# A change to a kernel

A Trainium2 kernel in raw Bass. Each change is traced through the code before it is run; then its result is given, and at the end why.

## The inputs

From the reference program:

~~~python
D_MODEL = 1024
BATCH = 1
SEQ = 256
DEPTH = 1
GRID_W = 64
CTX_LEN = 256
N_HEADS = 8
HEAD_DIM = 128
D_GDN = N_HEADS * HEAD_DIM
CONV_K = 5
GDN_CHUNK = 64
SGU_GROUPS = 8
SGU_GROUP_DIM = 128
D_SGU = SGU_GROUPS * SGU_GROUP_DIM
SGU_CHUNK = 128
ROWS_PER_CHUNK = SGU_CHUNK // GRID_W
N_EXPERT_GROUPS = 4
EXPERTS_PER_GROUP = 8
N_EXPERTS = N_EXPERT_GROUPS * EXPERTS_PER_GROUP
TOP_K = 2
D_EXPERT = 256
N_MOD = 6
EPS = 1e-6
COL_BETA = 3 * D_GDN
COL_A = COL_BETA + 2 * N_HEADS
COL_Z = COL_A + 2 * N_HEADS
COL_U = COL_Z + D_GDN
COL_V = COL_U + D_SGU
COL_GATE = COL_V + D_SGU
D_IN = COL_GATE + 2 * D_MODEL
DEPTH_2 = 2
N_AB = (DEPTH_2 + 1) // 2
N_C = DEPTH_2 // 2
A_HEADS = 8
A_KV_HEADS = 2
A_HEAD_DIM = 64
A_WIDTH = A_HEADS * A_HEAD_DIM
A_KV_WIDTH = A_KV_HEADS * A_HEAD_DIM
WINDOW = 128
Q_BLOCK = WINDOW
ROPE_BASE = 10000.0
B_WIDTH = D_MODEL // 2
CONV_W = 3
AB_IN_WIDTH = 2 * A_WIDTH + 2 * A_KV_WIDTH + 4 * B_WIDTH
AB_OUT_WIDTH = A_WIDTH + B_WIDTH
C_HEADS = 8
def setup_inputs(seed=0):
    out = dict(first_inputs(seed))
    for name, value in second_inputs(seed + 1).items():
        if name != "x":
            out[name + "_2"] = value
    return out
def setup_inputs(seed=0):
    import zlib
    import numpy as np
    out = dict(_drawn_inputs(seed))
    spreads = {}
    factors = {'ctx': 3.47,
     'c_ctx': 4.837,
     'gdn_norm_g': 3.363,
     'sgu_ln_g': 3.5,
     'sgu_ln_b': 8.0,
     'sgu_b': 3.494,
     'router_group_b': 45.946,
     'router_expert_b': 16.329,
     'ctx_2': 6.731,
     'b_ada_2': 3.404,
     'sink_ab_2': 64.0,
     'gnorm_c_2': 142.631}
    for name, (base, spread) in spreads.items():
        noise = np.random.default_rng([zlib.crc32(name.encode()), seed]).standard_normal(out[name].shape)
        drawn = base * np.exp(spread * noise) if base else spread * noise
        out[name] = __import__('jax').numpy.asarray(drawn.astype(out[name].dtype))
    for name, factor in factors.items():
        out[name] = (out[name] * factor).astype(out[name].dtype)
    return out
~~~

## The kernel

This version passes the check below. Parts that the changes do not touch are left out, as marked.

~~~python
import math
from contextlib import ExitStack
import numpy as np
import concourse.bass as bass
import concourse.mybir as mybir
F32 = mybir.dt.float32
I32 = mybir.dt.int32
ALU = mybir.AluOpType
ACT = mybir.ActivationFunctionType
AX = mybir.AxisListType
P = 128
D = 1024
KT = D // P
L = 256
TT = L // P
H = 8
PANEL = 512
HALF = PANEL // 2
RING = 3
CONV_K = 5
# ... lines 21 to 27 left out
PER_GROUP = 8
# ... lines 29 to 34 left out
EXTRA = 16
SLOTS = MAIN + EXTRA * WIN
ROUTER = GROUPS + N_EXPERTS
A_HEADS, A_DIM = 8, 64
# ... lines 39 to 45 left out
    parts, at = {}, 0
# ... lines 47 to 78 left out
    first = (d % (2 * half)) < half
# ... lines 80 to 101 left out
        self.panels = []
        self.issued = 0
        self.taken = 0
    def slot(self, n):
        return self.ring[:, n % RING]
# ... lines 107 to 113 left out
    def free(self, eng, n):
        eng.drain().then_inc(self.used[n % RING], 1)
    def load(self, sp, n):
        for src, dst in self.panels[n](self.slot(n)):
            sp.dma_start(dst, src).then_inc(self.loaded[n % RING], 16)
    def arrive(self, n):
        parts = sum(len(self.panels[m](self.slot(m))) for m in range(n % RING, n + 1, RING))
        return self.loaded[n % RING], 16 * parts
def build(nc, w, out, const_dram):
    _, parts, (small, ffn_end) = shape_constants()
    with ExitStack() as whole:
        def sem(name):
            return whole.enter_context(nc.semaphore(name))
        def sb(scope, name, shape, dt=F32):
            return scope.enter_context(nc.sbuf_tensor(name, shape, dt))
        def stage_sems(scope, prefix):
# ... lines 130 to 134 left out
            def make(what):
                held.append(nc.alloc_semaphore(prefix + what))
                return held[-1]
            return make
        ps = whole.enter_context(nc.psum_tensor("ps", [P, 8, 512], F32))
# ... lines 140 to 150 left out
        stream = Stream(ring, [sem(f"panel_loaded{i}") for i in range(RING)], [sem(f"panel_used{i}") for i in range(RING)])
        add = stream.panels.append
        def add_cols(src, cols, width=PANEL):
            add(lambda slot: [(src[:, :, cols:cols + width], slot[:, :, 0:width])])
        ktp = lambda a: a.rearrange("(kt p) n -> p kt n", p=P)
# ... lines 156 to 179 left out
        ab_in = []
        w_ab, w_ab_out = ktp(w["w_in_ab_2"][0]), w["w_out_ab_2"][0]
        def add_pieces(src, pieces):
            add(lambda slot: [(src[:, :, c:c + n], slot[:, :, at:at + n]) for at, c, n in pieces])
        for i in range(7):
            ab_in.append(len(stream.panels))
            if i == 1:
# ... lines 187 to 194 stand in the diff
        AB_OUT = len(stream.panels)
        half_rows = lambda g: w_ab_out[g * D // 4:(g + 1) * D // 4].rearrange("(kt p) n -> p kt n", p=P // 2)
        for i in range(2):
            cols = slice(i * PANEL, (i + 1) * PANEL)
            add(lambda slot, cols=cols: [(half_rows(g)[:, :, cols], slot[g * P // 2:(g + 1) * P // 2, 0:KT // 2]) for g in range(KV_HEADS)]
                + [(ktp(w_ab_out[D // 2:])[:, :, cols], slot[:, KT // 2:])])
# ... lines 201 to 219 stand in the diff
                count[0] += 1
                ins.then_inc(done, 1)
                eng.wait_ge(done, count[0])
# ... lines 223 to 225 left out
            sem = stage_sems(scope, prefix + "_")
# ... lines 227 to 266 left out
        def transpose_in(pe, bank, src, n, name=None):
            for i in range(n):
                ins = pe.transpose(ps[:, bank, i * P:(i + 1) * P], src(i), ident)
            return ins
# ... lines 271 to 273 left out
        with ExitStack() as first:
# ... lines 275 to 285 left out
            with ExitStack() as scope:
# ... lines 287 to 299 left out
                turned, moved_a, moved_v, b_turned, b_moved = (ssem(n) for n in ("turned", "moved_a", "moved_v", "b_turned", "b_moved"))
# ... lines 301 to 303 left out
                BLKS = PANEL // P
# ... lines 305 to 384 left out
                    def _(pool):
                        pool.memset(cpad[:, :, :], 0.0).then_inc(padded, 1)
                        pool.memset(eps[:, 0:1], EPS)
                        pool.memset(eps[:, 1:2], LN_EPS)
# ... lines 389 to 422 left out
            with ExitStack() as scope:
# ... lines 424 to 426 left out
                taps = sb(scope, "taps", [P, 24, CONV_K])
                xpad = sb(scope, "xpad", [P, 3, 2, L + CONV_K - 1])
                conv = sb(scope, "conv", [P, 3, 2, L])
# ... lines 430 to 439 left out
                turned, moved_a, moved_v = ssem("turned"), ssem("moved_a"), ssem("moved_v")
                conv_step, row_set, spread = ssem("conv_step"), ssem("row_set"), ssem("spread")
                N_TILES = 24
                BANKS = 4
# ... lines 444 to 454 left out
                    def _(sp):
                        sp.dma_start(taps_row[:, :], w["conv_w"][0]).then_inc(loaded, 16)
                        sp.dma_start(wba[:, :, :], w_in[:, :, COL_BA:COL_Z]).then_inc(loaded, 16)
                        sp.dma_start(rows[:, 0], row_bcast(w["a_log"][0].rearrange("a b -> (a b)"))).then_inc(loaded, 16)
                        sp.dma_start(rows[:, 1], row_bcast(w["dt_bias"][0].rearrange("a b -> (a b)"))).then_inc(loaded, 16)
                        stream.issue(sp, zuvg[0] + 1)
                    @block.gpsimd
                    def _(pool):
                        pool.memset(xpad[:, :, :, :], 0.0).then_inc(pad_zero, 1)
                        pool.memset(pick_row[:, :], 0.0).then_inc(row_set, 1)
                        pool.wait_ge(row_set, 1)
                        pool.memset(pick_row[:, 2 * H - 1:2 * H], 1.0).then_inc(row_set, 1)
# ... lines 467 to 606 left out
                    def _(pe):
                        for i in range(16):
                            src, t, half = (vT, kT)[i // 8], i % 8 // 2, i % 2
                            if i >= 4:
                                pe.wait_ge(moved_v if i % 2 else moved_a, (i - 4) // 2 + 1)
                            transpose_in(pe, i % 4, lambda m: src[:, 4 * half + m, t * P:(t + 1) * P], 4).then_inc(turned, 1)
# ... lines 613 to 616 left out
                    def _(act):
                        for i in range(0, 16, 2):
                            act.wait_ge(turned, i + 1)
                            move(act.copy, i).then_inc(moved_a, 1)
                    @block.vector
                    def _(dve):
                        for i in range(1, 16, 2):
                            dve.wait_ge(turned, i + 1)
                            move(dve.tensor_copy, i).then_inc(moved_v, 1)
            proj_in.close()
            with ExitStack() as scope:
                STEPS = 2 * TT
                UNITS = 2 * H
                BLK = 32
# ... lines 631 to 666 left out
                        def _(pe):
                            for t in range(2 * TT):
                                for d in range(2):
                                    ins = pe.matmul(ps[:, 0, (2 * t + d) * H:(2 * t + d + 1) * H], tri[:, d], glog[:, t, d * H:(d + 1) * H],
                                                    start=True, stop=True)
                            ins.then_inc(summed, 1)
# ... lines 673 to 682 left out
                        def _(act):
                            act.wait_ge(copied, 1)
                            act.activation(neg[:, :, :], gsum[:, :, :], ACT.Exp).then_inc(exped, 1)
                            act.wait_ge(bounded, 1)
                            act.activation(lnb[:, :, :], lnb[:, :, :], ACT.Ln).then_inc(exped, 1)
# ... lines 688 to 769 left out
                            def turn(n):
                                pe.wait_ge(nt_done, 2 * n + 2)
                                if n >= 2:
                                    pe.wait_ge(moved, n - 1)
                                transpose_in(pe, 6 + n % 2, lambda m: nt[:, step_of(n, 1), H + 4 * (n % 2) + m], 4).then_inc(turned, 1)
# ... lines 775 to 948 left out
                                def _(sp):
                                    store_solution(sp, 1)
                            if step == 0:
                                @block.gpsimd
                                def _(pool):
                                    pool.memset(t_of[1][1], 0.0)
                                    solve(pool, 1, SPLIT, BLK - 1)
# ... lines 956 to 970 left out
                            def _(sp):
                                if more:
                                    load_solution(sp, step + 1)
# ... lines 974 to 1249 left out
                        def _(act):
                            for i in range(KT):
                                dst = ygT if i < KT // 2 else ysT
                                kt = 2 * (i % (KT // 2))
                                act.wait_ge(turned, i + 1)
                                act.copy(dst[:, kt:kt + 2], ps[:, 4 + i % 4].rearrange("p (k t) -> p k t", k=2)).then_inc(moved, 1)
# ... lines 1256 to 1263 left out
                    ssem(n) for n in ("proj", "gated", "summed", "turned", "moved", "outed", "scaled", "added"))
# ... lines 1265 to 1270 left out
                    def _(sp):
                        sp.dma_start(xs[:, :, :], w["x"][0].rearrange("(t p) d -> p t d", p=P)).then_inc(x_loaded, 16)
                        for m in (mod2_x[0], mod2_c[0]):
                            sp.dma_start(m[:, :, :].rearrange("p r d -> p (r d)"), row_bcast(w["b_ada_2"][0])).then_inc(bias_loaded, 16)
                        stream.issue(sp, ab_in[0])
# ... lines 1276 to 1333 left out
                    def _(act):
                        for i in range(4):
                            act.wait_ge(turned, i + 1)
                            act.copy(mT[:, 2 * i:2 * i + 2], ps[:, i].rearrange("p (k t) -> p k t", k=2)).then_inc(moved, 1)
# ... lines 1338 to 1428 left out
                        def _(pool):
                            for i in range(PER_GROUP):
                                ins = pool.memset(order[:, i:i + 1], float(PER_GROUP - i))
                            ins.then_inc(ordered, 1)
# ... lines 1433 to 1571 left out
                    col_steps = msem("col_steps")
# ... lines 1573 to 1602 left out
                        def _(pool):
                            total = pool.value_load(extra_ids[0:1, EXTRA:], min_val=0, max_val=EXTRA)
                            for q in range(1, N):
                                if extra[q]:
                                    ask(pool, q, [(pool.value_load(extra_ids[0:1, x:x + 1], min_val=0, max_val=N_EXPERTS - 1), total > x)
                                                  for x in range(rounds[q][1] * ROUND, (rounds[q][1] + 1) * ROUND)])
# ... lines 1609 to 1758 left out
                        def _(sp):
                            sp.dma_start(grow[:, :], row_bcast(w["final_norm_g"])).then_inc(loaded, 16)
# ... lines 1761 to 1785 left out
        with ExitStack() as second:
            hT = sb(second, "hT", [P, KT, 2 * L])
# ... lines 1788 to 1802 left out
                        def _(sp):
                            if load_ctx:
                                sp.dma_start(cs[:, :, :], w["ctx_2"][0].rearrange("(t p) d -> p t d", p=P)).then_inc(loaded, 16)
# ... lines 1806 to 1839 left out
                        ssem(n) for n in ("proj", "scaled", "added", "stats", "std", "steps", "mv_done", "loaded", "normed", "stored"))
# ... lines 1841 to 1904 left out
            with ExitStack() as ab:
                big = sb(ab, "big", [P, const_dram.shape[1] - ffn_end])
                def bigc(name):
                    at, n = parts[name]
                    return big[:, at - ffn_end:at - ffn_end + n]
                AT = 4
                qa = sb(ab, "qa", [P, AT, 2 * L])
                ka = sb(ab, "ka", [P, 2 * L])
                kraw = sb(ab, "kraw", [P, 1, 2 * L])
# ... lines 1914 to 1929 stand in the diff
                    rot_sin = conv_of[:, 0].rearrange("p (b t) -> p b t", b=2)
                    items = [qa[:, j, L:] for j in range(AT)] + [ka[:, L:]]
# ... lines 1932 to 1941 left out
                    BANKS = 4
# ... lines 1943 to 1945 left out
                    bias_loaded, taps_loaded, col_steps = ssem("bias_loaded"), ssem("taps_loaded"), ssem("col_steps")
                    with nc.Block() as block:
                        @block.sync
                        def _(sp):
                            sp.dma_start(taps_row[:, :], w["conv_ab_2"][0]).then_inc(taps_loaded, 16)
                            sp.dma_start(sink[:, :], row_bcast(w["sink_ab_2"][0])).then_inc(loaded, 16)
# ... lines 1952 to 1966 stand in the diff
# ... lines 1967 to 1978 left out
                            for i, (name, j) in enumerate(pieces):
# ... lines 1980 to 2005 left out
                                else:
                                    for kt in range(KT):
                                        ins = pe.matmul(bank, slot[:, kt, c0:c0 + P], hT[:, kt], start=(kt == 0), stop=(kt == KT - 1))
                                ins.then_inc(proj, 1)
# ... lines 2010 to 2015 stand in the diff
                            act.wait_ge(zeroed, 1)
                            for i, (name, j) in enumerate(pieces):
                                if on_dve[i]:
                                    continue
                                bank = ps[:, i % BANKS]
# ... lines 2021 to 2023 left out
                                elif name == "xb":
                                    ins = act.copy(up[:, j, :, 1:1 + L], seqs(bank))
# ... lines 2026 to 2032 stand in the diff
# ... lines 2033 to 2044 left out
                            def convolve(j):
                                dve.wait_ge(moved_v, j + 1)
                                for c in range(3):
# ... lines 2048 to 2057 stand in the diff
                            dot(dve, 0)
# ... lines 2059 to 2068 left out
                            for i, (name, j) in enumerate(pieces):
                                if on_dve[i]:
# ... lines 2071 to 2076 left out
                                    dve.wait_ge(moved_a, count(pieces.index(("xb", j))))
                                    dve.tensor_tensor(part, seqs(ps[:, i % BANKS]), part, ALU.mult).then_inc(moved_v, 1)
                                    convolve(j)
                            for v in range(4):
# ... lines 2081 to 2097 stand in the diff
                    halves = slice(0, A_DIM), slice(A_DIM, P)
                    ssem = stage_sems(scope, "att_")
# ... lines 2100 to 2114 stand in the diff
                                if 0 <= k < N_CTX:
                                    pe.wait_ge(summed, k + 1)
                                elif k >= N_CTX:
                                    pe.wait_ge(biased, k - N_CTX + 1)
# ... lines 2119 to 2125 stand in the diff
                                pe.wait_ge(scaled, i + 1)
                                if i >= 2:
                                    pe.wait_ge(moved, i - 1)
                                transpose_in(pe, 2 + i % 2, lambda m: s_buf[:, i % BUF, m * P:(m + 1) * P], n_keys(t) // P).then_inc(turned, 1)
                            def outputs(u):
                                t = work[2 * u][0]
                                pe.wait_ge(moved, 2 * u + 2)
                                if u >= 2:
                                    pe.wait_ge(gated, u - 1)
# ... lines 2135 to 2146 stand in the diff
                                    outputs((i - LAG - 2) // 2)
                        @block.vector
                        def _(dve):
                            def soft(i):
                                t, j, g = work[i]
# ... lines 2152 to 2158 stand in the diff
                                    win = bigc("win").rearrange("p (t k) -> p t k", t=TT)[:, t - TT]
                                    dve.scalar_tensor_tensor(out=s, in0=bank, scalar=A_DIM ** -0.5, in1=win, op0=ALU.mult, op1=ALU.add).then_inc(biased, 1)
                                    dve.wait_ge(biased, i - N_CTX + 1)
                                    dve.tensor_reduce(row[:, 0:1], s, AX.X, ALU.max).then_inc(row_step, 1)
# ... lines 2163 to 2167 left out
                            def invert(i):
                                row = small_t[:, i]
                                dve.wait_ge(summed, i + 1)
                                dve.wait_ge(sunk, i + 1)
                                dve.tensor_tensor(row[:, 4:5], row[:, 2:3], row[:, 3:4], ALU.add).then_inc(inverted, 1)
                                dve.wait_ge(inverted, 2 * i + 1)
                                dve.reciprocal(row[:, 4:5], row[:, 4:5]).then_inc(inverted, 1)
# ... lines 2175 to 2182 stand in the diff
                            for i in range(N + LAG + 1):
                                if i < N:
# ... lines 2185 to 2190 stand in the diff
                        def _(act):
                            def exps(i):
                                t, j, g = work[i]
                                h = head_of(j, g)
                                keys, row = n_keys(t), small_t[:, i]
                                s = s_buf[:, i % BUF, 0:keys]
                                act.wait_ge(maxed, i + 1)
                                if t >= TT:
                                    act.activation(s, s, ACT.Exp, bias=row[:, 1:2], accum_out=row[:, 2:3]).then_inc(summed, 1)
# ... lines 2200 to 2206 stand in the diff
                                t = work[i][0]
                                act.wait_ge(turned, i + 1)
                                if i >= BUF:
                                    act.wait_ge(outed, (i - BUF) // 2 + 1)
# ... lines 2211 to 2218 left out
                        def _(pool):
                            for k in range(2):
                                pool.memset(keys_of[halves[1 - k], k], 0.0).then_inc(zeroed, 1)
                            for i, (t, _, _) in enumerate(work):
                                s = s_buf[:, i % BUF, 0:n_keys(t)]
                                pool.wait_ge(inverted, 2 * i + 2)
# ... lines 2225 to 2231 stand in the diff
                def _(dve):
                    dve.tensor_copy(gate1[:, :], mod2_x[1][:, 2])
            rows2.close()
            high.close()
            with ExitStack() as rec:
# ... lines 2237 to 2248 left out
                with ExitStack() as scope:
                    near1 = sb(scope, "near1", [P, H, 2 * L])
                    ssem = stage_sems(scope, "cproj_")
                    proj, moved_a, moved_v, sig = (ssem(n) for n in ("proj", "moved_a", "moved_v", "sig"))
                    abs_done, near1_done, ln_done, logf_done = (ssem(n) for n in ("abs_done", "near1_done", "ln_done", "logf_done"))
                    summed, q_scaled, arg, lexp, lk, lq, level, put_done = (
# ... lines 2255 to 2261 stand in the diff
                    n_sig = lambda i: sum(1 for n, _ in pieces[:i + 1] if n in ("zf", "zb"))
# ... lines 2263 to 2272 left out
                    both_banks = lambda n: ps[:, bank_at(n):bank_at(n) + 2].rearrange("p b (h c) -> p (b h) c", h=4)
# ... lines 2274 to 2280 stand in the diff
                                for x in range(TT):
# ... lines 2282 to 2290 left out
                                    for h in range(H):
                                        keys, queries = (k(d, x)[:, h], q(x)[:, h]) if g == 0 else (lb(d, x, g - 1)[:, h], lb(d, x, g - 1)[:, h])
                                        ins = pe.matmul(ps[:, bank_at(n) + h // 4, h % 4 * P:(h % 4 + 1) * P], keys, queries, start=True, stop=True)
                                    ins.then_inc(level, 1)
# ... lines 2295 to 2301 stand in the diff
                                if earlier:
                                    pe.wait_ge(moved_v if on_dve[earlier[-1]] else moved_a, count(earlier[-1]))
                                bank, slot = ps[:, bank_of(i)], stream.slot(n)
# ... lines 2305 to 2369 left out
                                dve.tensor_scalar(bT[name == "zb"][:, j], ps[:, bank_of(i)], 0.0, None, ALU.min).then_inc(moved_v, 1)
# ... lines 2371 to 2429 left out
                with ExitStack() as scope:
# ... lines 2431 to 2436 left out
                    keys = lambda m: chunk(kT, m % 2, m // 2)
                    logs_of = lambda m: chunk(bT, m % 2, m // 2)
                    S = [state[:, d * H:(d + 1) * H] for d in DIRS]
# ... lines 2440 to 2454 stand in the diff
# ... lines 2455 to 2493 left out
                        def _(act):
                            def decay(m):
                                act.activation(dn[:, m], logs_of(m)[:, :, last[m % 2]], ACT.Exp).then_inc(dn_done, 1)
                                act.wait_ge(ks_arg, m + 1)
# ... lines 2498 to 2518 stand in the diff
                                pool.wait_ge(ks_exp, m + 1)
                                pool.tensor_tensor(ksf[m % 4][:, :, :], ksf[m % 4][:, :, :], keys(m), ALU.mult).then_inc(ks_done, 1)
                            for d in DIRS:
                                part = chunk(bT, d, TT + 1)
# ... lines 2523 to 2528 stand in the diff
                        @block.tensor
# ... lines 2530 to 2539 stand in the diff
# ... lines 2540 to 2545 left out
                            def outputs(step):
# ... lines 2547 to 2552 stand in the diff
                                        pe.wait_ge(q_far, d + 1)
                                    pe.wait_ge(state_done, 2 * step + d - 1)
                                    x = tile_at(step, d)
                                    for h in range(H):
# ... lines 2557 to 2568 stand in the diff
                yT = hT[:, KT // 2:].rearrange("p k t -> p (k t)").rearrange("p (k t) -> p k t", k=KT)
# ... lines 2570 to 2577 left out
                    moved = ssem("moved")
# ... lines 2579 to 2634 left out
~~~

## The check

Each version is built for the chip and then run in the instruction-level simulator with its race detector on. The run must end, and the outputs must be finite and agree with the reference within bounds. A version can fail by a data race, a semaphore race, a deadlock, NaN or inf, wrong values, a read of memory that it has not written, or a refusal by the build. The simulator fills memory that was never written with NaN and refuses most reads of bytes that still belong to an earlier tile.

## Change 1, to the kernel above

~~~diff
--- before.py
+++ after.py
@@ -187,8 +187,14 @@
                 add_pieces(w_ab, [(0, 512, 256), (256, 768, 128), (384, 1024, 128)])
             elif i == 2:
                 add_pieces(w_ab, [(0, 896, 128), (128, 1152, 128), (256, 1280, 256)])
+            elif i == 3:
+                add_pieces(w_ab, [(0, 1536, 256), (256, 2304, 256)])
+            elif i == 4:
+                add_cols(w_ab, 2560)
+            elif i == 5:
+                add_cols(w_ab, 3072, HALF)
             else:
-                add_cols(w_ab, i * PANEL, PANEL if i < 6 else HALF)
+                add_cols(w_ab, 1792 if i else 0)
             if i < 6:
                 ada2[1].append(len(stream.panels))
                 add_cols(pkt(w["w_ada_2"][1]), i * PANEL)
@@ -201,19 +207,19 @@
         C_IN = len(stream.panels)
         lend = lambda: add(lambda slot: [])
         c_panel = {}
-        for name, at in (("zf", 2), ("q", 0), ("zb", 4), (None, 0), ("g", 8), (None, 0), ("i", 6), (None, 0)):
+        for name, at in (("zf", 2), ("zf", 3), ("q", 0), ("q", 1), ("zb", 4), ("zb", 5), (None, 0),
+                         ("g", 8), ("i", 6), (None, 0), ("i", 7), ("g", 9), (None, 0)):
             if name is None:
                 C_LENT = len(stream.panels)
                 lend()
                 continue
-            c_panel[name] = len(stream.panels)
-            for i in range(2):
-                add_cols(ktp(w["w_in_c_2"][0]), (at + i) * PANEL)
+            c_panel.setdefault(name, []).append(len(stream.panels))
+            add_cols(ktp(w["w_in_c_2"][0]), at * PANEL)
         C_OUT = len(stream.panels)
         for i in range(2):
             add_cols(ktp(w["w_out_c_2"][0]), i * PANEL)
         END = len(stream.panels)
-        C_FREED = (c_panel["g"] - 1) // RING
+        C_FREED = (c_panel["g"][0] - 1) // RING
         def chained(eng, done):
             count = [0]
             def link(ins):
@@ -1914,16 +1920,17 @@
                 va = sb(ab, "va", [P, 2 * TT, KV_HEADS, A_DIM])
                 sga = sb(ab, "sga", [P, AT, 2 * L])
                 sgb = sb(ab, "sgb", [P, AT, 2 * L])
-                bg = sb(ab, "bg", [P, AT, 2 * L])
+                weights = sb(ab, "weights", [P, AT, 2 * L])
                 up = sb(ab, "up", [P, AT, 2, L + 2])
                 taps_row = sb(ab, "taps_row2", [3, AT * P])
                 taps = sb(ab, "taps2", [P, AT, 3])
                 sink = sb(ab, "sink", [P, A_HEADS])
-                catT = hT
+                half_tiles = lambda m: m[1][:, 0:2].rearrange("p r (a n) -> p (r a) n", a=2)
+                catA, catB = half_tiles(mod2_x), half_tiles(mod2_c)
                 seqs = lambda a: a.rearrange("p (s t) -> p s t", s=2)
                 pieces = [("q", j) for j in range(AT)] + [("k", 0), ("v", 0)]
-                pieces += [(n, j) for n in ("ga", "xb", "bg", "cg", "gb") for j in range(AT)]
-                first_tile = {"q": 0, "k": 4, "v": 5, "ga": 6, "xb": 10, "bg": 14, "cg": 18, "gb": 22}
+                pieces += [(n, j) for n in ("ga", "xb", "cg", "gb") for j in range(AT)]
+                first_tile = {"q": 0, "k": 4, "v": 5, "ga": 6, "xb": 10, "cg": 14, "gb": 18}
                 with ExitStack() as scope:
                     conv_of = sb(scope, "conv_of", [P, AT - 1, 2 * L])
                     conv = lambda j: conv_of[:, j] if j < AT - 1 else kraw[:, 0]
@@ -1952,15 +1959,15 @@
                             sp.dma_start(mod2_x[1][:, :, :].rearrange("p r d -> p (r d)"), row_bcast(w["b_ada_2"][1])).then_inc(bias_loaded, 16)
                             sp.dma_start(mod2_c[1][:, :, :].rearrange("p r d -> p (r d)"), row_bcast(w["b_ada_2"][1, 0:2 * D])).then_inc(bias_loaded, 16)
                             sp.dma_start(big[:, :], const_dram[:, ffn_end:]).then_inc(loaded, 16)
-                            stream.issue(sp, AB_OUT + RING)
+                            stream.issue(sp, AB_OUT + 2)
                         @block.gpsimd
                         def _(pool):
                             pool.memset(up[:, :, :, :], 0.0).then_inc(zeroed, 1)
-                            pool.wait_ge(proj, len(pieces))
+                            pool.wait_ge(col_steps, 8)
                             for j in range(2):
                                 pool.wait_ge(moved_a, count(at_piece("gb", j)))
                                 pool.wait_ge(gated, j + 1)
-                                pool.tensor_tensor(catT[:, AT + j], conv(j), sgb[:, j], ALU.mult)
+                                pool.tensor_tensor(catB[:, j], conv(j), sgb[:, j], ALU.mult)
                         @block.tensor
                         def _(pe):
                             def rotate(r):
@@ -2010,6 +2017,7 @@
                                 if i in ROTATE_AT:
                                     rotate(ROTATE_AT.index(i))
                             stream.free(pe, ab_in[last_panel])
+                            total(pe, 4)
                             total(pe, 5)
                         @block.scalar
                         def _(act):
@@ -2026,7 +2034,7 @@
                                 elif name in ("ga", "gb"):
                                     ins = act.activation((sga if name == "ga" else sgb)[:, j], bank, ACT.Silu)
                                 else:
-                                    ins = act.copy(ka[:, :] if name == "k" else {"q": qa, "bg": bg}[name][:, j], bank)
+                                    ins = act.copy(ka[:, :] if name == "k" else qa[:, j], bank)
                                 ins.then_inc(moved_a, 1)
                         @block.vector
                         def _(dve):
@@ -2048,10 +2056,13 @@
                                     src = up[:, j, :, c:c + L]
                                     if c == 0:
                                         link(dve.tensor_scalar(seqs(conv(j)), src, taps[:, j, 0:1], None, ALU.mult))
+                                        continue
+                                    ins = dve.scalar_tensor_tensor(out=seqs(conv(j)), in0=src, scalar=taps[:, j, c:c + 1], in1=seqs(conv(j)),
+                                                                   op0=ALU.mult, op1=ALU.add)
+                                    if c == 1:
+                                        link(ins)
                                     else:
-                                        link(dve.scalar_tensor_tensor(out=seqs(conv(j)), in0=src, scalar=taps[:, j, c:c + 1], in1=seqs(conv(j)),
-                                                                      op0=ALU.mult, op1=ALU.add))
-                                dve.tensor_tensor(conv(j), conv(j), bg[:, j], ALU.mult).then_inc(gated, 1)
+                                        ins.then_inc(gated, 1)
                             dve.wait_ge(turned, 1)
                             dve.tensor_copy(taps[:, :, :], ps[:, 6, 0:3 * AT].rearrange("p (j c) -> p j c", c=3)).then_inc(taps_done, 1)
                             dve.wait_ge(bias_loaded, 32)
@@ -2081,17 +2092,17 @@
                                 to_columns(dve, 1, v, (mod2_x, mod2_c)[v // 2][1][:, v % 2], col_steps, 2 * v)
                             dot(dve, 5)
                             put(dve, 4)
-                            dve.wait_ge(proj, len(pieces))
+                            dve.wait_ge(col_steps, 8)
                             dve.wait_ge(gated, AT)
                             for j in range(2, AT):
                                 dve.wait_ge(moved_a, count(at_piece("gb", j)))
-                                dve.tensor_tensor(catT[:, AT + j], conv(j), sgb[:, j], ALU.mult)
+                                dve.tensor_tensor(catB[:, j], conv(j), sgb[:, j], ALU.mult)
                             put(dve, 5)
                 with ExitStack() as scope:
                     BUF, LAG = 4, 3
-                    SCORES = (0, 1, 6, 7)
+                    SCORES = (0, 1, 6)
                     s_buf = up[:, :, :, :].rearrange("p j s t -> p (j s t)")[:, 0:BUF * 2 * L].rearrange("p (b k) -> p b k", b=BUF)
-                    pT = bg[:, 0:BUF]
+                    pT = weights[:, 0:BUF]
                     small_t = sb(scope, "softmax_rows", [P, 2 * TT * A_HEADS, 5])
                     minus_sink = sb(scope, "minus_sink", [P, A_HEADS])
                     keys_of = sb(scope, "keys_of", [P, KV_HEADS, 2 * L])
@@ -2100,15 +2111,34 @@
                     scored, biased, lowered, maxed, summed, sunk, inverted, scaled, turned, moved, outed, gated, row_step = (
                         ssem(n) for n in ("scored", "biased", "lowered", "maxed", "summed", "sunk", "inverted", "scaled", "turned", "moved", "outed",
                                           "gated", "row_step"))
-                    zeroed, keys_moved = ssem("zeroed"), ssem("keys_moved")
+                    zeroed, keys_moved, bg_proj, bg_gated = (ssem(n) for n in ("zeroed", "keys_moved", "bg_proj", "bg_gated"))
+                    OUT_BANKS, BG_BANK = (4, 7), 5
+                    out_of = lambda u: ps[:, OUT_BANKS[u % 2], 0:P]
+                    BG_FIRST, BG_PERIOD = 6, KT + 2
+                    bg_step = lambda i: divmod(i - 1 + BG_FIRST, BG_PERIOD)
                     work = [(t, j, g) for t in range(2 * TT) for j in range(AT) for g in range(KV_HEADS)]
                     head_of = lambda j, g: g * AT + j
                     N = len(work)
                     N_CTX = TT * A_HEADS
                     n_keys = lambda t: 2 * L if t >= TT else L
                     with nc.Block() as block:
+                        @block.sync
+                        def _(sp):
+                            stream.issue(sp, C_IN + 1)
                         @block.tensor
                         def _(pe):
+                            def project_bg(j, kts):
+                                if j == 0 and 0 in kts:
+                                    pe.wait_ge(*stream.arrive(ab_in[6]))
+                                if j and 0 in kts:
+                                    pe.wait_ge(bg_gated, j)
+                                for kt in kts:
+                                    ins = pe.matmul(ps[:, BG_BANK], stream.slot(ab_in[6])[:, kt, j * P:(j + 1) * P], hT[:, kt],
+                                                    start=(kt == 0), stop=(kt == KT - 1))
+                                if KT - 1 in kts:
+                                    ins.then_inc(bg_proj, 1)
+                                    if j == AT - 1:
+                                        stream.free(pe, ab_in[6])
                             def scores(i):
                                 t, j, g = work[i]
                                 k = i - len(SCORES)
@@ -2119,7 +2149,7 @@
                                 if i == 0:
                                     pe.wait_ge(zeroed, 2)
                                     pe.wait_ge(keys_moved, 2)
-                                pe.matmul(ps[:, SCORES[i % 4], 0:n_keys(t)], qa[:, j, t * P:(t + 1) * P], keys_of[:, g, 0:n_keys(t)],
+                                pe.matmul(ps[:, SCORES[i % len(SCORES)], 0:n_keys(t)], qa[:, j, t * P:(t + 1) * P], keys_of[:, g, 0:n_keys(t)],
                                           start=True, stop=True).then_inc(scored, 1)
                             def turn(i):
                                 t = work[i][0]
@@ -2135,12 +2165,16 @@
                                 n = n_keys(t) // P
                                 for m in range(n):
                                     for g in range(KV_HEADS):
-                                        ins = pe.matmul(ps[halves[g], 4 + u % 2, 0:P], va[:, m, g], pT[:, (2 * u + g) % BUF, m * P:(m + 1) * P],
+                                        ins = pe.matmul(out_of(u)[halves[g]], va[:, m, g], pT[:, (2 * u + g) % BUF, m * P:(m + 1) * P],
                                                         start=(m == 0), stop=(m == n - 1))
                                 ins.then_inc(outed, 1)
+                            project_bg(0, range(BG_FIRST))
                             for i in range(N + LAG + 1):
                                 if i < N:
                                     scores(i)
+                                j, kt = bg_step(i)
+                                if i and j < AT and kt < KT:
+                                    project_bg(j, [kt])
                                 if LAG <= i < N + LAG:
                                     turn(i - LAG)
                                 if i >= LAG + 2 and (i - LAG) % 2 == 0:
@@ -2152,7 +2186,7 @@
                                 h = head_of(j, g)
                                 keys, row = n_keys(t), small_t[:, i]
                                 dve.wait_ge(scored, i + 1)
-                                bank = ps[:, SCORES[i % 4], 0:keys]
+                                bank = ps[:, SCORES[i % len(SCORES)], 0:keys]
                                 if t >= TT:
                                     dve.wait_ge(turned, i - BUF + 1)
                                     s = s_buf[:, i % BUF, 0:keys]
@@ -2175,8 +2209,11 @@
                             def gate(u):
                                 t, j, _ = work[2 * u]
                                 dve.wait_ge(outed, u + 1)
-                                dve.tensor_tensor(catT[:, j, t * P:(t + 1) * P], ps[:, 4 + u % 2, 0:P], sga[:, j, t * P:(t + 1) * P],
+                                dve.tensor_tensor(catA[:, j, t * P:(t + 1) * P], out_of(u), sga[:, j, t * P:(t + 1) * P],
                                                   ALU.mult).then_inc(gated, 1)
+                            def gate_bg(j):
+                                dve.wait_ge(bg_proj, j + 1)
+                                dve.tensor_tensor(catB[:, j], ps[:, BG_BANK], catB[:, j], ALU.mult).then_inc(bg_gated, 1)
                             dve.tensor_copy(keys_of[halves[1], 1], ka[halves[1], :]).then_inc(keys_moved, 1)
                             dve.tensor_scalar(minus_sink[:, :], sink[:, :], -1.0, None, ALU.mult).then_inc(lowered, 1)
                             dve.wait_ge(lowered, 1)
@@ -2185,6 +2222,9 @@
                                     soft(i)
                                 if 1 <= i < N + 1:
                                     invert(i - 1)
+                                j, kt = bg_step(i)
+                                if kt == KT and j < AT:
+                                    gate_bg(j)
                                 if i >= LAG + 2 and (i - LAG) % 2 == 0:
                                     gate((i - LAG - 2) // 2)
                         @block.scalar
@@ -2200,7 +2240,7 @@
                                 else:
                                     if i >= BUF:
                                         act.wait_ge(turned, i - BUF + 1)
-                                    act.activation(s, ps[:, SCORES[i % 4], 0:keys], ACT.Exp, bias=row[:, 1:2], scale=A_DIM ** -0.5,
+                                    act.activation(s, ps[:, SCORES[i % len(SCORES)], 0:keys], ACT.Exp, bias=row[:, 1:2], scale=A_DIM ** -0.5,
                                                    accum_out=row[:, 2:3]).then_inc(summed, 1)
                                 act.activation(row[:, 3:4], sink[:, h:h + 1], ACT.Exp, bias=row[:, 1:2]).then_inc(sunk, 1)
                             def move(i):
@@ -2225,7 +2265,7 @@
                                 pool.wait_ge(summed, i + 1)
                                 pool.tensor_scalar(s, s, small_t[:, i, 4:5], None, ALU.mult).then_inc(scaled, 1)
             targets = [(cs[:, t], mod2_c[0][:, 2]) for t in range(TT)] + [(xs[:, t], mod2_x[0][:, 2]) for t in range(TT)]
-            residual_block("res0", 0, AB_OUT, lambda i, kt: hT[:, kt, i * P:(i + 1) * P], targets, C_IN + RING)
+            residual_block("res0", 0, AB_OUT, lambda i, kt: (catA, catB)[kt // AT][:, kt % AT, i * P:(i + 1) * P], targets, C_IN + RING)
             modulate_block("mod1", 1, False)
             with nc.Block() as block:
                 @block.vector
@@ -2255,7 +2295,7 @@
                         ssem(n) for n in ("summed", "q_scaled", "arg", "lexp", "lk", "lq", "level", "put_done"))
                     LN = 2
                     pieces = [("zf", j) for j in range(H)] + [("q", j) for j in range(H)] + [("zb", j) for j in range(H)]
-                    pieces += [("g", j) for j in range(2 * TT)] + [("i", j) for j in range(2 * 2 * TT)]
+                    pieces += [("g", j) for j in range(TT)] + [("i", j) for j in range(2 * 2 * TT)]
                     ZB, I_AT = pieces.index(("zb", 0)), pieces.index(("i", 0))
                     on_dve = [n in ("zf", "zb") for n, j in pieces]
                     count = lambda i: sum(1 for m in range(i + 1) if on_dve[m] == on_dve[i])
@@ -2274,7 +2314,7 @@
                     with nc.Block() as block:
                         @block.sync
                         def _(sp):
-                            stream.issue(sp, END)
+                            stream.issue(sp, C_OUT)
                         @block.tensor
                         def _(pe):
                             def scores(d, g):
@@ -2295,7 +2335,7 @@
                             for i, (name, j) in enumerate(pieces):
                                 of = TT if name == "g" else 4
                                 first_of, last_of = j % of == 0, j % of == of - 1
-                                n = c_panel[name] + j // of
+                                n = c_panel[name][j // of]
                                 if first_of:
                                     pe.wait_ge(*stream.arrive(n))
                                 earlier = [m for m in range(i) if bank_of(m) == bank_of(i)]
@@ -2440,15 +2480,18 @@
                     last = (P - 1, 0)
                     pair = lambda bank: ps[:, bank:bank + 2].rearrange("p b (h c) -> p (b h) c", h=4)
                     head = lambda bank, h: ps[:, bank + h // 4, h % 4 * P:(h % 4 + 1) * P]
-                    turn_bank, state_bank, out_bank = (lambda m: m % 2 * 2), (lambda d: 4 + 2 * d), (lambda d: 2 * d)
+                    TURN_BANK, GATE_BANK = 0, 2
+                    state_bank, out_bank = (lambda d: 4 + 2 * d), (lambda d: 2 * d)
                     ssem = stage_sems(scope, "rec_")
                     ks_arg, ks_exp, ks_done, turned, moved, dn_done, s_done, state_done, q_exp, q_near, q_far, o_done, o_added = (ssem(n) for n in (
                         "ks_arg", "ks_exp", "ks_done", "turned", "moved", "dn_done", "s_done", "state_done", "q_exp", "q_near", "q_far", "o_done", "o_added"))
-                    gn_loaded = ssem("gn_loaded")
+                    gn_loaded, gate_proj, gate_moved, gate_silued = (ssem(n) for n in ("gn_loaded", "gate_proj", "gate_moved", "gate_silued"))
+                    late_gate = lambda t: sg[:, t, PANEL:]
                     with nc.Block() as block:
                         @block.sync
                         def _(sp):
                             sp.dma_start(gn[:, :], row_bcast(w["gnorm_c_2"][0])).then_inc(gn_loaded, 16)
+                            stream.issue(sp, END)
                         @block.vector
                         def _(dve):
                             def update(step):
@@ -2498,21 +2541,29 @@
                                 act.activation(ksf[m % 4][:, :, :], ksf[m % 4][:, :, :], ACT.Exp).then_inc(ks_exp, 1)
                             def move(m):
                                 act.wait_ge(turned, m + 1)
-                                act.copy(keys(m), pair(turn_bank(m))).then_inc(moved, 1)
+                                act.copy(keys(m), pair(TURN_BANK)).then_inc(moved, 1)
+                            def move_gate(t):
+                                act.wait_ge(gate_proj, t + 1)
+                                act.copy(late_gate(t), ps[:, GATE_BANK + t]).then_inc(gate_moved, 1)
                             def decay_queries(step, d):
                                 act.wait_ge(dn_done, KEYS)
                                 act.activation(chunk(bT, d, step), chunk(bT, d, step), ACT.Exp).then_inc(q_exp, 1)
                             decay(0)
                             decay(1)
+                            move_gate(0)
                             for m in range(2, KEYS):
                                 move(m - 2)
                                 decay(m)
+                            move_gate(1)
                             decay_queries(TT, 0)
                             decay_queries(TT, 1)
                             move(KEYS - 2)
                             move(KEYS - 1)
                             decay_queries(TT + 1, 0)
                             decay_queries(TT + 1, 1)
+                            act.wait_ge(gate_moved, TT)
+                            for t in range(TT):
+                                act.activation(late_gate(t), late_gate(t), ACT.Silu).then_inc(gate_silued, 1)
                         @block.gpsimd
                         def _(pool):
                             for m in range(KEYS):
@@ -2523,6 +2574,7 @@
                                 pool.wait_ge(q_exp, 2 + d + 1)
                                 pool.tensor_tensor(part, part, qT[:, :, (tile_at(TT + 1, d) - TT) * P:(tile_at(TT + 1, d) - TT + 1) * P], ALU.mult).then_inc(q_far, 1)
                             pool.wait_ge(gn_loaded, 16)
+                            pool.wait_ge(gate_silued, TT)
                             for t in range(TT):
                                 g = sg[:, t].rearrange("p (h c) -> p h c", h=H)
                                 pool.tensor_tensor(g, g, gn[:, :].unsqueeze(1).to_broadcast([P, H, P]), ALU.mult)
@@ -2530,10 +2582,21 @@
                         def _(pe):
                             def turn(m):
                                 pe.wait_ge(ks_done, m + 1)
-                                if m >= 2:
-                                    pe.wait_ge(moved, m - 1)
-                                transpose_in(pe, turn_bank(m), lambda i: ksf[m % 4][:, i], 4)
-                                transpose_in(pe, turn_bank(m) + 1, lambda i: ksf[m % 4][:, 4 + i], 4).then_inc(turned, 1)
+                                if m:
+                                    pe.wait_ge(moved, m)
+                                transpose_in(pe, TURN_BANK, lambda i: ksf[m % 4][:, i], 4)
+                                transpose_in(pe, TURN_BANK + 1, lambda i: ksf[m % 4][:, 4 + i], 4).then_inc(turned, 1)
+                            def gate(t, first, last):
+                                n = c_panel["g"][1]
+                                if t == 0 and first == 0:
+                                    pe.wait_ge(*stream.arrive(n))
+                                for kt in range(first, last):
+                                    ins = pe.matmul(ps[:, GATE_BANK + t], hT[:, kt, L + t * P:L + (t + 1) * P], stream.slot(n)[:, kt],
+                                                    start=(kt == 0), stop=(kt == KT - 1))
+                                if last == KT:
+                                    ins.then_inc(gate_proj, 1)
+                                    if t == TT - 1:
+                                        stream.free(pe, n)
                             def add_keys(step):
                                 for d in DIRS:
                                     pe.wait_ge(moved, 2 * step + d + 1)
@@ -2547,6 +2610,7 @@
                                 for d in DIRS:
                                     if step == TT:
                                         pe.wait_ge(moved, KEYS)
+                                        pe.wait_ge(gate_moved, TT)
                                         pe.wait_ge(q_near, d + 1)
                                     else:
                                         pe.wait_ge(o_added, d + 1)
@@ -2557,12 +2621,19 @@
                                         pe.matmul(head(out_bank(d), h), chunk(bT, d, step)[:, h], S[d][:, h], start=True, stop=False)
                                         ins = pe.matmul(head(out_bank(d), h), scT[d][x - TT][:, h], vtok[:, x, h * P:(h + 1) * P], start=False, stop=True)
                                     ins.then_inc(o_done, 1)
+                            gate(0, 0, KT)
                             turn(0)
+                            gate(1, 0, 2)
                             turn(1)
-                            for step in range(TT):
-                                add_keys(step)
-                                turn(2 * step + 2)
-                                turn(2 * step + 3)
+                            gate(1, 2, 4)
+                            add_keys(0)
+                            turn(2)
+                            gate(1, 4, 6)
+                            turn(3)
+                            gate(1, 6, KT)
+                            add_keys(1)
+                            turn(4)
+                            turn(5)
                             outputs(TT)
                             add_keys(TT)
                             outputs(TT + 1)
~~~

### Trace

1. Hunks in order.
- Panels of `w_ab` are reordered; `ab_in[6]` becomes the bg columns at 1792.
- C panels are interleaved; `c_panel` holds lists.
- `bg` becomes `weights`. `catA`/`catB` lie in rows 0:2 of `mod2_x[1]`/`mod2_c[1]`. Four bg pieces go.
- First AB block: issue stops at `AB_OUT + 2`, `proj` waits become `col_steps` 8, `total(pe, 4)` is added, and the third tap increments `gated`.
- Attention: score banks 0,1,6, outputs 4,7, bg in 5; new `bg_proj`, `bg_gated`.
- `residual_block` reads `catA`/`catB`.
- C projection: two g pieces, issue to `C_OUT`.
- Recurrence: turns in banks 0,1, late gate in 2,3, new `gate_*` semaphores, issue to `END`.

2. Columns. xb is 1280–1791, bg 1792–2303, cg 2304–2815, gb 2816–3327. Panel 3 holds xb 2,3 and cg 0,1, which are tiles 12–15. Panel 4 at 2560 holds cg 2,3 and gb 0,1, tiles 16–19. Panel 5 at 3072, width 256, holds gb 2,3, tiles 20,21. `first_tile` gives cg 14 and gb 18, so they match. `1792 if i else 0` gives 0 for i=0 and 1792 for i=6.

3. Ring. Relative to `ab_in[0]`=0, ab i is 2i, ada i is 2i+1, `ab_in[6]`=12, the AB_OUT panels are 13 and 14, and C_IN is 15. Panel 13 needs 10 (ab5) freed, 14 needs 11 (ada5), and both belong to the first block. Panel 15 needs 12, freed by `stream.free(pe, ab_in[6])` in attention, where `stream.issue(sp, C_IN + 1)` now sits. No issue waits on a later block's free.

4. Can the first AB block deadlock? PE tile 18 reuses tile 14's bank (18%4=2), and tile 14 is cg 0, read by DVE. Previously, tile 22 was the first to wait on a DVE piece. The added `total(pe, 4)` suggests that `total(3)` comes around panel 5, at tile 20 or later. If a `put(dve, 3)` preceded cg 0, the two engines would hold each other. The placement of `total` and of puts 0–3 is in lines left out, so this remains an open risk without a finding. `dot(4)` alone is harmless: its panel 9 needs panel 6, whose tiles 12–15 reuse banks of tiles 8–11, none of which DVE reads.

5. Convolution. c=0 and c=1 are linked, so each completes before its successor reads `conv(j)`; c=2 increments `gated`. Pool waits `gated` j+1 and DVE waits `gated` AT before reading. The removed bg multiply returns in `gate_bg`.

6. Do `catB` writes clobber live rows? `mod2_c[1]` has two rows of 1024, giving 4 x 512 = AT x 2L. The readers printed are `to_columns(dve, 1, v, ...)` for v=0..3, starting counts 0,2,4,6, hence 8 in total. Pool and DVE both wait 8. `put` 4 and 5 concern output columns 2048–3071, row 2 of `mod2_x[1]`, which `gate1` later reads; `catA` stops at row 1. The removed `proj` wait protected hT, no longer written there.

7. bg schedule. `project_bg(0, range(6))` runs first. At i=1, divmod(6,10)=(0,6); i=2 gives (0,7) and increments `bg_proj`; i=3 gives kt=8, where DVE calls `gate_bg(0)`. i=5 starts j=1 behind `bg_gated` 1. j=1 ends at i=12 and is gated at 13; j=2 runs 15–22, gated 23; j=3 runs 25–32, gated 33. The range ends at 35, so all four complete. i=0 gives (0,5), excluded by `if i and`. kt 0 through 7 occur once each, with `start` only at kt 0.

8. Bank conflicts in attention. Scores(i) reuses the bank of i-3: `summed` i-2 covers both DVE's max and ACT's exp in context rows, and `biased` covers the bias operation for i-3 ≥ 16. Outputs alternate 4 and 7 behind `gated` u-1. Turns use 2,3; bg uses 5 alone. The open group in bank 5 shares no zero region with another, because the Trainium skill's PSUM page limits a group's clear to its bank and quadrants. Each DVE gate has one PSUM input.

9. Circular waits in attention? At i=5, PE wants `summed` 3 (exps(2), no turn needed), `bg_gated` 1 from DVE i=3, then turn(2) and outputs(0). DVE at i=3 needs `scored` 4 and `bg_proj` 1, both issued by PE before i=5. At i=25, `bg_gated` 3 comes from DVE i=23, which needs `bg_proj` 3 from PE i=22 and outputs(9) from PE i=23. PE runs ahead in each case.

10. C panels. Relative to C_IN: zf 0,1; q 2,3; zb 4,5; lent 6; g0 7; i0 8; lent 9; i1 10; g1 11; lent 12; C_OUT 13,14. Lent entries keep their slot and old positions. i1 follows g0's free, and g1 follows i0's. Only g1 stays unfreed at that block's end; C_OUT+1 follows it, and its issue moved to the recurrence. `c_panel["g"][0]` is still 7, so `C_FREED` is unchanged. The g pieces use only index 0, the i pieces 0 and 1. `bank_of` and hidden insertion points in that loop cannot be checked.

11. Recurrence on PE and ACT. gate(0) needs panel 11, issued earlier. ACT does decay(0), decay(1), move_gate(0), move(0). turn(1) waits `moved` 1, available after turn(0). turn(2) waits move(1), turn(3) waits move(2), turn(4) waits move(3). move_gate(1) needs gate(1,6,KT), issued before add_keys(1). turn(5) waits move(4), which follows decay_queries(TT,0/1); these need `dn_done` 6, all from ACT after `ks_arg` 6. `ks_arg` 5 and 6 reuse ksf slots 0 and 1, turned by then; DVE's exact order is left out. With s_done for steps 0 and 1 already issued by PE, no cycle is visible.

12. Banks and values. outputs(TT) for banks 2,3 waits `gate_moved` TT, and for 0,1 `moved` KEYS. ACT copies `sg[:, t, PANEL:]`, waits `gate_moved`, then applies Silu; Pool waits `gate_silued` TT before the multiply. hT must still hold the modulated input during gate. `yT` on hT comes after this stage, but the placement of ksf and other recurrence buffers is left out; no printed line writes hT here.

13. Weighing. The riskiest new access is writing `catB` over modulation rows, closed by `wait_ge(col_steps, 8)`. The largest open danger is a first-block deadlock from cg moving ahead to tile 14, which printed lines do not establish. hT lifetime in the recurrence is next. Every visible count and bank closes, so a pass is forecast with moderate confidence.

Verdict before the run: it passes the check (chance of passing: 70 in 100).

### Result

The version passed the check. It also gave the right result on a Trainium2 chip.

## Why change 1 passed

A near version failed with a data race:

~~~text
PsumBankConflict: PSUM bank conflict (core 0): PE WRITE(ps) and the earlier DVE READ(ps) both use PSUM bank 4, partitions 0-31, and nothing orders them: the earlier instruction is DVE instruction #1156 and engine PE is only synchronized with DVE instructions through #1155.
Prior Instruction I-9098 : DVE TensorTensor wait:S[att_outed]>=14 out=[dt.float32@mod2_x1_set+896:[[3072, 128], [1, 128]]] in=[dt.float32@ps_set+2176:[[4096, 128], [1, 128]], dt.float32@sga_set+896:[[2048, 128], [1, 128]]] op=AluOpType.mult  update:S[att_gated]++1
[cut]
~~~

From that version to this one:

~~~diff
--- before.py
+++ after.py
@@ -2101,5 +2101,5 @@
                 with ExitStack() as scope:
                     BUF, LAG = 4, 3
-                    SCORES = (0, 1, 6, 7)
+                    SCORES = (0, 1, 6)
                     s_buf = up[:, :, :, :].rearrange("p j s t -> p (j s t)")[:, 0:BUF * 2 * L].rearrange("p (b k) -> p b k", b=BUF)
                     pT = weights[:, 0:BUF]
@@ -2113,6 +2113,6 @@
                                           "gated", "row_step"))
                     zeroed, keys_moved, bg_proj, bg_gated = (ssem(n) for n in ("zeroed", "keys_moved", "bg_proj", "bg_gated"))
-                    OUT_BANK, BG_BANK = 4, 5
-                    out_of = lambda u: ps[:, OUT_BANK, u % 2 * P:(u % 2 + 1) * P]
+                    OUT_BANKS, BG_BANK = (4, 7), 5
+                    out_of = lambda u: ps[:, OUT_BANKS[u % 2], 0:P]
                     BG_FIRST, BG_PERIOD = 6, KT + 2
                     bg_step = lambda i: divmod(i - 1 + BG_FIRST, BG_PERIOD)
@@ -2150,5 +2150,5 @@
                                     pe.wait_ge(zeroed, 2)
                                     pe.wait_ge(keys_moved, 2)
-                                pe.matmul(ps[:, SCORES[i % 4], 0:n_keys(t)], qa[:, j, t * P:(t + 1) * P], keys_of[:, g, 0:n_keys(t)],
+                                pe.matmul(ps[:, SCORES[i % len(SCORES)], 0:n_keys(t)], qa[:, j, t * P:(t + 1) * P], keys_of[:, g, 0:n_keys(t)],
                                           start=True, stop=True).then_inc(scored, 1)
                             def turn(i):
@@ -2187,5 +2187,5 @@
                                 keys, row = n_keys(t), small_t[:, i]
                                 dve.wait_ge(scored, i + 1)
-                                bank = ps[:, SCORES[i % 4], 0:keys]
+                                bank = ps[:, SCORES[i % len(SCORES)], 0:keys]
                                 if t >= TT:
                                     dve.wait_ge(turned, i - BUF + 1)
@@ -2241,5 +2241,5 @@
                                     if i >= BUF:
                                         act.wait_ge(turned, i - BUF + 1)
-                                    act.activation(s, ps[:, SCORES[i % 4], 0:keys], ACT.Exp, bias=row[:, 1:2], scale=A_DIM ** -0.5,
+                                    act.activation(s, ps[:, SCORES[i % len(SCORES)], 0:keys], ACT.Exp, bias=row[:, 1:2], scale=A_DIM ** -0.5,
                                                    accum_out=row[:, 2:3]).then_inc(summed, 1)
                                 act.activation(row[:, 3:4], sink[:, h:h + 1], ACT.Exp, bias=row[:, 1:2]).then_inc(sunk, 1)
~~~

The easiest place to break is the PSUM bank of the attention outputs. The only wait of `outputs(u)` on the gates is `gated` u-1, which covers gates up to u-2, so `gate(u-1)` may still be reading. Here `OUT_BANKS, BG_BANK = (4, 7), 5` puts neighbouring u in different banks, and that wait is enough for the shared bank.

The near version kept both halves in bank 4, at columns `u % 2 * P`. Its message names the DVE read waiting for `att_outed` 14: `gate(13)`, at ps+2176, which is bank 4, column 128. The PE write must be in `outputs(14)`, the u=14 matmuls into bank 4, columns 0–127: in that block only `outputs` writes bank 4, and `outputs(15)` already waits for `gated` 14. Before it, `turn(30)` orders PE only behind `invert(30)`, which DVE issues just before `gate(13)`; this fits #1155 and #1156. Earlier u were likely ordered through ACT's later exps, but ACT's loop is left out.

The message shows that disjoint columns do not help. The Trainium skill's PSUM page has the same rule: two engines must be kept apart by bank and quadrant, not by address.

Bank 7 came from `SCORES = (0, 1, 6)`. Every index became `len(SCORES)`, and k = i-3 keeps the `summed` and `biased` waits on the previous user of the bank.

The trace in hindsight. The forecast was right. Step 8 decided it: "Outputs alternate 4 and 7 behind `gated` u-1", although it did not say that u-1 itself may still be gated, and step 13 ranked `catB` as riskiest instead. One detail of step 11 is false: `decay(5)` increments `dn_done` to 6 before it waits for `ks_arg` 6, not after. ACT still passes that wait before `decay_queries`, so the step's conclusion stands. 

The bg schedule (last trip 35, gates at 3, 13, 23, 33) and the panel numbers recount correctly. Steps 4, 10, 11 and 12 rested partly on left-out lines: `total` and `put` placement, `bank_of`, DVE's order in the recurrence, and buffer placement. Step 6 inferred two `col_steps` increments per call. The passing run settles the first-block deadlock and the hT lifetime for this version; the chip run gave the right result too.

To carry over. When PSUM banks are reassigned to make room for new work, list for each alternating buffer which earlier read its wait covers, and check that two neighbouring uses do not share a bank, even at disjoint columns, where that wait does not cover the earlier one's read. Where the bank list changes length, check every index and the reuse distance.
